# A change to a kernel

A Trainium2 kernel in raw Bass. Each change is traced through the code before it is run; then its result is given, and at the end why.

## The inputs

From the reference program:

~~~python
D_MODEL = 2048
BATCH = 1
SEQ = 512
DEPTH = 1
DEC_BATCH = 8
DEC_SEQ = 8
PAST_LEN = 4096
PAGE_SIZE = 128
A_HEAD = 64
A_WIDTH = D_MODEL // 2
A_HEADS = A_WIDTH // A_HEAD
A_DECAY_LORA = 64
A_ICL_LORA = 64
A_GATE_LORA = 160
A_GN_EPS = 64e-5
B_HEADS = 8
B_QK_HEAD = (D_MODEL // 2) // B_HEADS
B_V_HEAD = 2 * B_QK_HEAD
B_QK_WIDTH = B_HEADS * B_QK_HEAD
B_V_WIDTH = B_HEADS * B_V_HEAD
RET_CHUNK = 128
ROT_BASE = 10000.0
N_KEYS = 128
N_EXPERTS = N_KEYS * N_KEYS
PEER_HEADS = 8
PEER_QDIM = 256
PEER_TOPK = 16
PEER_BLOCK = 128
NORM_EPS = 1e-6
SHIFT_W = 3 * A_WIDTH + A_DECAY_LORA + A_ICL_LORA + A_GATE_LORA
A_SPLITS = [A_WIDTH, 2 * A_WIDTH, 3 * A_WIDTH, 3 * A_WIDTH + A_DECAY_LORA,
            3 * A_WIDTH + A_DECAY_LORA + A_ICL_LORA]
IN_SPLITS = [SHIFT_W, SHIFT_W + B_QK_WIDTH, SHIFT_W + 2 * B_QK_WIDTH,
             SHIFT_W + 2 * B_QK_WIDTH + B_V_WIDTH, SHIFT_W + 2 * B_QK_WIDTH + 2 * B_V_WIDTH]
IN_W = IN_SPLITS[-1] + 2 * D_MODEL
def setup_inputs(seed: int = 0) -> dict:
    key = jax.random.key(seed)
    ks = jax.random.split(key, 32)
    def nrm(k, shape, scale):
        return jax.random.normal(k, shape, F32) * scale
    L = DEPTH
    return {
        'x_prompt': nrm(ks[0], (BATCH, SEQ, D_MODEL), 1.0),
        'x_sample': nrm(ks[1], (DEC_BATCH, DEC_SEQ, D_MODEL), 1.0),
        'state_shift': nrm(ks[2], (L, DEC_BATCH, SHIFT_W), 1.0),
        'state_wkv': nrm(ks[3], (L, DEC_BATCH, A_HEADS, A_HEAD, A_HEAD), 0.3),
        'state_ret': nrm(ks[4], (L, DEC_BATCH, B_HEADS, B_QK_HEAD, B_V_HEAD), 0.3),
        'norm1': 1.0 + nrm(ks[5], (L, D_MODEL), 0.02),
        'w_in': nrm(ks[6], (L, D_MODEL, IN_W), D_MODEL ** -0.5),
        'mu_shift': jax.random.uniform(ks[7], (L, SHIFT_W), F32),
        'w0': jax.random.uniform(ks[8], (L, A_WIDTH), F32, -4.0, 1.0),
        'w_w2': nrm(ks[9], (L, A_DECAY_LORA, A_WIDTH), 0.1 * A_DECAY_LORA ** -0.5),
        'a0': nrm(ks[10], (L, A_WIDTH), 0.1),
        'w_a2': nrm(ks[11], (L, A_ICL_LORA, A_WIDTH), 0.1 * A_ICL_LORA ** -0.5),
        'w_g2': nrm(ks[12], (L, A_GATE_LORA, A_WIDTH), A_GATE_LORA ** -0.5),
        'k_k': 0.85 + nrm(ks[13], (L, A_WIDTH), 0.05),
        'k_a': 1.0 + nrm(ks[14], (L, A_WIDTH), 0.05),
        'r_k': nrm(ks[15], (L, A_WIDTH), 0.1),
        'lnx_w': 1.0 + nrm(ks[16], (L, A_WIDTH), 0.02),
        'lnx_b': nrm(ks[17], (L, A_WIDTH), 0.02),
        'w_pa': nrm(ks[18], (L, A_WIDTH, D_MODEL), A_WIDTH ** -0.5),
        'w_pb': nrm(ks[19], (L, B_V_WIDTH, D_MODEL), B_V_WIDTH ** -0.5),
        'w_out': nrm(ks[20], (L, D_MODEL, D_MODEL), D_MODEL ** -0.5),
        'norm2': 1.0 + nrm(ks[21], (L, D_MODEL), 0.02),
        'peer_wq': nrm(ks[22], (L, D_MODEL, PEER_HEADS * PEER_QDIM), D_MODEL ** -0.5),
        'peer_keys': nrm(ks[23], (L, PEER_HEADS, 2, N_KEYS, PEER_QDIM // 2), (PEER_QDIM // 2) ** -0.5),
        'peer_u': nrm(ks[24], (L, N_EXPERTS, D_MODEL), D_MODEL ** -0.5),
        'peer_v': nrm(ks[25], (L, N_EXPERTS, D_MODEL), PEER_HEADS ** -0.5),
        'norm_f': 1.0 + nrm(ks[26], (D_MODEL,), 0.02),
    }
def setup_inputs(seed=0):
    import zlib
    import numpy as np
    out = dict(_drawn_inputs(seed))
    spreads = {}
    factors = {'w_w2': 6.602, 'lnx_w': 10.471, 'lnx_b': 10.995, 'norm_f': 24.264, 'norm2': 9.109}
    for name, (base, spread) in spreads.items():
        noise = np.random.default_rng([zlib.crc32(name.encode()), seed]).standard_normal(out[name].shape)
        drawn = base * np.exp(spread * noise) if base else spread * noise
        out[name] = jnp.asarray(drawn.astype(out[name].dtype))
    for name, factor in factors.items():
        out[name] = (out[name] * factor).astype(out[name].dtype)
    return out
~~~

## The kernel

This version passes the check below. Parts that the changes do not touch are left out, as marked.

~~~python
from contextlib import ExitStack
import numpy as np
import concourse.bass as bass
from concourse import mybir
F32 = mybir.dt.float32
F32R = mybir.dt.float32r
U32 = mybir.dt.uint32
ALU = mybir.AluOpType
ACT = mybir.ActivationFunctionType
AX = mybir.AxisListType
P = 128
D = 2048
DC = D // P
TP = 512
NSEQ, LSEQ = 8, 8
TS = NSEQ * LSEQ
T = TP + TS
# ... lines 18 to 24 left out
PH = 8
NK = 128
TOPK = 16
NTT = -(-T // P)
# ... lines 29 to 32 left out
RC = 128
NRC = TP // RC
# ... lines 35 to 40 left out
class Steps:
    def __init__(self, sem, names):
        self.sem, self.names, self.n = sem, {x: k + 1 for k, x in enumerate(names)}, len(names)
        self.told = 0
    def ahead(self, eng):
# ... lines 46 to 56 left out
        self.tiles = [("l", n) for n in range(3)] + [(x, 0) for x in "rkv"]
# ... lines 58 to 74 left out
def project3(pe, out, wh, wl, ah, al, k=DC):
# ... lines 76 to 85 left out
    return nc.alloc_sbuf_tensor_at(name, shape, dt, offset=nc.sbuf_base - 4 * int(np.prod(shape[1:])))
def low(dve, out, whole, high):
    return dve.tensor_tensor(out, whole, high.bitcast(F32), ALU.subtract)
def norm_stage(nc, K, tag, src, dst, gain, load=None, store=None, parts=None):
    if parts:
        K.normed_by = src, gain
        return
    with ExitStack() as ctx:
        ld = [ctx.enter_context(nc.semaphore(tag + f"_loaded{q}")) for q in range(4)] if load is not None else []
        sq = ctx.enter_context(nc.semaphore(tag + "_squared"))
        ss = ctx.enter_context(nc.semaphore(tag + "_summed"))
        ms = ctx.enter_context(nc.semaphore(tag + "_mean"))
        rs = ctx.enter_context(nc.semaphore(tag + "_rstd"))
        dn = ctx.enter_context(nc.semaphore(tag + "_normed"))
        st = ctx.enter_context(nc.semaphore(tag + "_stored")) if store is not None else None
# ... lines 101 to 104 left out
        def _(sp):
            if load is not None:
                for q in range(4):
                    sp.dma_start(src[:, 4 * q:4 * q + 4, :], load[:, 4 * q:4 * q + 4, :]).then_inc(ld[q], 16)
# ... lines 109 to 139 left out
def inverse_plan():
    return [
# ... lines 142 to 145 left out
        ("D1", "G", "IF", "L", None, None),
        ("f8", "H", "E", None, "A", None),
        ("D2", "J", "A", "B", None, None),
        ("D", "L", "B", "G", None, None),
# ... lines 150 to 153 left out
        ("h", "L", "G", "B", None, None),
        ("Z", "J", "B", "Z", None, None),
    ]
def rwkv_stage(nc, K, a):
    with ExitStack() as ctx:
        def sb(name, shape):
            return ctx.enter_context(nc.sbuf_tensor("rwkv_" + name, shape, F32))
        def sem(name):
            return ctx.enter_context(nc.semaphore("rwkv_" + name))
# ... lines 163 to 169 stand in the diff
        par = sb("par", [P, PAIRS, 10])
        lmu = sb("lmu", [P, 3])
# ... lines 172 to 179 left out
        gbuf = sb("gbuf", [P, T])
        zx = sb("zx", [P, 3, 1 + TP + NSEQ * (LSEQ + 1)])
# ... lines 182 to 188 stand in the diff
        xm = sb("xm", [P, NCH, 4, C])
        edge = sb("edge", [P, NCH, 2, C])
# ... lines 191 to 194 left out
        big = um = cs[:, 0:NSEQ * HEAD].rearrange("p (b v) -> p b v", b=NSEQ)
        vm = cse[:, 0:NSEQ * HEAD].rearrange("p (b v) -> p b v", b=NSEQ)
        r1, y1 = kk[:, 0:HEAD], kk[:, HEAD:2 * HEAD]
# ... lines 198 to 200 left out
        ROWS2 = [slice(HEAD * h, HEAD * h + HEAD) for h in range(2)]
# ... lines 202 to 204 left out
        mats = {x: by_chunk(y) for x, y in zip("ABEGHJL", (rs, ks, kk, at, sg, cs, cse))}
        def part(x, c):
            return x[:, C * c:C * c + C]
# ... lines 208 to 220 left out
        v_s = Steps(sem("vector"), ["sh_r", "sh_k", "ksq", "sh_v", "cse", "max", "rp", "b", "pq", "bv"]
# ... lines 222 to 227 left out
        p_s = Steps(sem("pool"), ["kp"])
        made, copied, gate_out = sem("tile_made"), sem("tile_copied"), sem("gate_stored")
# ... lines 230 to 235 stand in the diff
        after.update({x: 1 for x in chain if x[0] in "RU"})
        points = ["w", "a", "g", "ss", "bon", "x"] + [x[0] for x in plan] + chain + ["sY", "sU", "sV", "sS"]
# ... lines 238 to 242 left out
        assert total == DC * per, total
        assert ends["bon"] == [0] and ends["U5"] + ends["R5"] == [1] and ends["sS"] == [2]
        consts = sem("consts")
        w_in, split_h, split_l = sem("tile_in"), sem("tile_high"), [sem("tile_low0"), sem("tile_low1")]
# ... lines 247 to 257 left out
        W, A = K.ps[:, 4:6, 0:HT], K.ps[:, 6:8, 0:HT]
# ... lines 259 to 261 left out
        def evacuate(act, z, src, n=P):
# ... lines 263 to 285 left out
        CONSTS = 16 * (7 + 2 * 6)
        block = ctx.enter_context(nc.Block())
# ... lines 288 to 302 stand in the diff
                        sp.dma_start(raw[:, :, :], src).then_inc(w_in, 16)
            load(0)
# ... lines 305 to 307 left out
            for h, r in enumerate(ROWS2):
                own = slice(C * h, C * h + C)
# ... lines 310 to 316 left out
            for n in range(1, 4):
                load(n)
# ... lines 319 to 338 left out
        def _(pool):
# ... lines 340 to 370 left out
            for i in range(PAIRS):
                pool.wait_ge(v_s.sem, v_s.of(i, "rp"))
                pool.wait_ge(a_s.sem, a_s.of(i, "exp"))
                pool.tensor_tensor(kf[:, :], kf[:, :], cs[:, :], ALU.mult).then_inc(p_s.step("kp"), 1)
# ... lines 375 to 377 left out
        @block.scalar
        def _(act):
# ... lines 380 to 387 stand in the diff
                    act.wait_ge(w_in, 16 * n + 16)
                    act.copy(wh[:, n % 2, :, 0:m], raw[:, :, 0:m]).then_inc(split_h, 1)
            def copy_out(n):
                x, j = tiles[n]
# ... lines 392 to 399 left out
                elif x == "g":
                    act.wait_ge(gate_out, 16 * j)
                    act.copy(halves(gbuf[:, :]), Z[n % 2]).then_inc(copied, 1)
# ... lines 403 to 416 left out
            for c in range(DC):
                act.copy(K.hn_high[:, c, :], K.hn[:, c, :]).then_inc(hn_h, 1)
# ... lines 419 to 431 left out
            for i in range(PAIRS):
# ... lines 433 to 436 left out
                act.copy(halves(gg[:, :]), W).then_inc(a_s.step("gg"), 1)
# ... lines 438 to 444 left out
                act.activation(cs[:, :], cs[:, :], ACT.Exp, scale=DECAY).then_inc(a_s.step("exp"), 1)
# ... lines 446 to 451 left out
                for j, (n, g) in enumerate(products):
                    name, _, _, to, _, _ = plan[n]
                    s = slice(GRP * g, GRP * g + GRP)
                    if to and name not in by_vector:
                        act.wait_ge(pe_s.sem, pe_s.of(i, label(n, g)))
                        src = X[j % 4][:, 0:GRP * C].rearrange("p (a b) -> p a b", a=GRP)
                        act.copy(zz[:, s, :] if to == "Z" else mats[to][:, s, :], src).then_inc(a_s.step(label(n, g)), 1)
# ... lines 459 to 461 left out
                for c in range(NCH - 1):
                    act.wait_ge(pe_s.sem, pe_s.of(i, f"Y{c}"))
                    act.copy(yy[:, c, :], X[2][:, 0:HEAD]).then_inc(a_s.step(f"Y{c}"), 1)
# ... lines 465 to 481 left out
        def _(pe):
            pe_s.ahead(pe)
            def project_pieces(lo, hi):
                for q in range(lo, hi):
# ... lines 486 to 489 left out
                    if c == 0:
                        pe.wait_ge(split_l[n % 2], n // 2 + 1)
# ... lines 492 to 521 left out
            for i in range(PAIRS):
# ... lines 523 to 545 left out
                for c in range(NCH):
# ... lines 547 to 557 left out
                    both(y[:, 2 * C:3 * C], part(vs, c), eye[:, :]).then_inc(pe_s.step(f"x{c}"), 1)
# ... lines 559 to 633 left out
                both(X[0], b, cs[:, 0:NSEQ * HEAD], stop=False)
                both(X[0], k, cse[:, 0:NSEQ * HEAD], start=False).then_inc(pe_s.step("sS"), 1)
# ... lines 636 to 641 left out
                    decay_rows(i + 1)
        @block.vector
# ... lines 644 to 651 stand in the diff
                    k = slice(4 * quarters[0], 4 * quarters[-1] + 4)
                    last = low(dve, wl[:, n % 2, k, 0:m], raw[:, k, 0:m], wh[:, n % 2, k, 0:m])
                    if 3 in quarters:
                        last.then_inc(split_l[n % 2], 1)
            lows(0)
            for c in range(DC):
                dve.wait_ge(hn_h, c + 1)
                low(dve, K.low[:, c, :], K.hn[:, c, :], K.hn_high[:, c, :]).then_inc(hn_l, 1)
            lows(1)
            dve.wait_ge(consts, CONSTS)
            for t, (n, out) in enumerate(((P, lo0), (P, lo1), (32, lo2))):
                lows(t + 2)
# ... lines 664 to 669 left out
            for i in range(PAIRS):
# ... lines 671 to 681 left out
                dve.tensor_tensor(ksq[:, :], kk[:, :], kk[:, :], ALU.mult).then_inc(v_s.step("ksq"), 1)
# ... lines 683 to 691 left out
                dve.tensor_tensor(cse[:, :], cs[:, :], sg[:, :], ALU.subtract).then_inc(v_s.step("cse"), 1)
# ... lines 693 to 710 left out
                dve.tensor_tensor(bb[:, :], kk[:, :], at[:, :], ALU.mult).then_inc(v_s.step("b"), 1)
# ... lines 712 to 719 left out
                dve.tensor_tensor(halves(ksq[:, :]), W, halves(vs[:, :]), ALU.mult).then_inc(v_s.step("bv"), 1)
# ... lines 721 to 821 left out
                dve.tensor_tensor(kk[:, :], kk[:, :], ksq[:, :], ALU.add)
                dve.drain()
                dve.tensor_tensor(oo[:, :], kk[:, :], gg[:, :], ALU.mult).then_inc(v_s.step("oa"), 1)
                dve.drain()
def ret_stage(nc, K, a):
    K.x1_at = nc.sbuf_base - 4 * DC * T
    K.hn_at = K.low.manual_sbuf_range[0]
    assert K.hn_high_at == K.x1_at
    K.high = K.hn_high
    with ExitStack() as ctx:
        def sb(name, shape, dt=F32):
            return ctx.enter_context(nc.sbuf_tensor("ret_" + name, shape, dt))
        def sem(name):
            return ctx.enter_context(nc.semaphore("ret_" + name))
# ... lines 836 to 851 stand in the diff
        ot, o2, gate, ob = (sb(x, [P, 2, T]) for x in ("ot", "o2", "gate", "ob"))
        rstd, gbuf = sb("rstd", [P, T]), sb("gbuf", [P, T])
# ... lines 854 to 859 left out
        tiles = [(x, 0) for x in TILES[:4]]
        for i in range(HB - 1):
# ... lines 862 to 867 stand in the diff
        for c in range(NRC):
            fill_of.update({f"o{c}": 3, f"R{c}": 4})
        fill_of[f"o{NRC}"] = 4
# ... lines 871 to 878 left out
        assert total == len(TILES) * DC
        def ended(i, x):
            return [4 + len(TILES) * i + t for t in ends[x]]
        pe_s = Steps(sem("tensor"), ["swq", "swk", "t0", "t1", "t2"]
                     + [f"s{c}" for c in range(NT)] + [x for c in range(NRC) for x in (f"o{c}", f"R{c}")]
                     + [f"o{NRC}"] + [f"RS{p}" for p in range(4)] + ["ss"])
        v_s = Steps(sem("vector"), ["q", "k"] + [f"s{c}" for c in range(NT)]
                    + [f"R{c}" for c in range(NRC)] + [f"RS{p}" for p in range(4)] + ["ms", "ob"])
        a_s = Steps(sem("scalar"), ["vt0", "vt1", "vt2"] + [f"o{c}" for c in range(NT)] + ["sq", "rstd"])
        w_in = [sem("w_in0"), sem("w_in1")]
        made, split_h, split_l, copied = sem("tile_made"), sem("weights_high"), sem("weights_low"), sem("tile_copied")
# ... lines 890 to 894 left out
        def chunk(c):
            return slice(RC * c, RC * c + (RC if c < NRC else TS))
        block = ctx.enter_context(nc.Block())
# ... lines 898 to 911 stand in the diff
                    if i >= 2:
                        sp.wait_ge(v_s.sem, v_s.of(i - 2, "ms"))
                    sp.dma_start(con[:, i % 2, :], a["c_ret"][i]).then_inc(cons[i % 2], 16)
            def state_in(i):
# ... lines 916 to 922 stand in the diff
            head_in(0)
            state_in(0)
            for n in range(2, 6):
                load(n)
            for i in range(HB):
                for t in range(len(TILES)):
                    n = 4 + len(TILES) * i + t
                    load(n + 2)
# ... lines 931 to 933 left out
                            state_in(i)
                    if tiles[n][0] == "G":
# ... lines 936 to 941 stand in the diff
            def pieces(lo, hi):
# ... lines 943 to 950 stand in the diff
                        t = slice(h * HT, (h + 1) * HT)
                        pe.matmul(z[:, h, :], w, K.high[:, c, t], start=(c == 0), stop=False)
                        pe.matmul(z[:, h, :], w, K.low[:, c, t], start=False, stop=False)
                    for h in range(2):
                        t = slice(h * HT, (h + 1) * HT)
                        last = pe.matmul(z[:, h, :], v, K.high[:, c, t], start=False, stop=(c == DC - 1))
# ... lines 957 to 960 left out
            def head(i):
# ... lines 962 to 993 left out
                for c in range(NRC):
                    pe.wait_ge(v_s.sem, v_s.of(i, f"R{c - 1}" if c else f"s{NRC}"))
# ... lines 996 to 1007 left out
                pe.wait_ge(a_s.sem, a_s.of(i, f"o{NRC - 1}"))
# ... lines 1009 to 1016 left out
                last.then_inc(pe_s.step(f"o{NRC}"), 1)
                fill(f"o{NRC}")
                for p in range(4):
                    pe.wait_ge(v_s.sem, v_s.of(i, f"R{NRC - 1}" if p < 3 else "RS0"))
                    for b in (2 * p, 2 * p + 1):
                        last = pe.matmul(X[1 + p % 3][:, VH * (b % 2):VH * (b % 2) + VH], kds[:, b, :],
                                         vt[0:TS, NRC, :], start=True, stop=True)
# ... lines 1024 to 1035 left out
        @block.scalar
        def _(act):
# ... lines 1038 to 1047 stand in the diff
                act.wait_ge(made, n + 1)
                z = Z[n % 2]
                if x == "q":
                    act.wait_ge(v_s.sem, v_s.of(j, "q", 1))
                    last = act.copy(halves(qr[:, :]), z)
                elif x == "k":
                    act.wait_ge(v_s.sem, v_s.of(j, "k", 1))
                    last = act.activation(halves(kr[:, :]), z, ACT.Copy, scale=float(P) ** -0.5)
                elif x in ("v0", "v1"):
                    act.wait_ge(pe_s.sem, pe_s.of(j, "t2", 1))
                    last = act.copy(halves(vf[:, int(x[1]), :]), z)
                elif x in ("g0", "g1"):
                    act.wait_ge(v_s.sem, v_s.of(j, "ob", 1))
                    last = act.activation(halves(gate[:, int(x[1]), :]), z, ACT.Silu)
                else:
# ... lines 1063 to 1069 stand in the diff
                part(n + 2)
            def head(i):
                def finished(x):
                    for n in ended(i, x):
                        part(n + 2)
                        tile_out(n)
                for k, x in enumerate(points):
                    if k:
                        finished(points[k - 1])
                    if x == "t2":
                        for b in range(2):
                            act.wait_ge(pe_s.sem, pe_s.of(i, f"t{b}"))
                            act.copy(vt[:, 2 * b:2 * b + 2, :], X[b].rearrange("p (c v) -> p c v", c=2))\
                                .then_inc(a_s.step(f"vt{b}"), 1)
                        act.wait_ge(pe_s.sem, pe_s.of(i, "t2"))
                        act.copy(vt[0:TS, NRC, :], X[2][0:TS, 0:VH]).then_inc(a_s.step("vt2"), 1)
                    elif x in [f"o{c}" for c in range(NT)]:
# ... lines 1087 to 1091 left out
                        if c == NRC:
# ... lines 1093 to 1101 left out
                act.dma_start(a["ret_out"][i, :, 0, :], rst[:, NRC % 2, :]).then_inc(stored, 16)
# ... lines 1103 to 1105 left out
            act.wait_ge(stored, 48 * HB + 48)
        @block.vector
# ... lines 1108 to 1117 stand in the diff
            def head(i):
                own = head_constants(i)
                def finished(x):
                    for n in ended(i, x):
                        part(n + 2)
# ... lines 1123 to 1189 left out
    K.gb_raw = K.gate_raw[DC:2 * DC]
    K.merged_into = m
def merge_b_stage(nc, K, a, m, m_low, oh, m_high):
    assert K.merged_into is m
    K.m_low, K.ob_high = m_low, oh
def out_stage(nc, K, a, m_high, m_low, x1):
    m, bh = K.merged_into, K.ob_high
    with ExitStack() as ctx:
        def sb(name, shape, dt=F32):
            return ctx.enter_context(nc.sbuf_tensor("mo_" + name, shape, dt))
        def sem(name):
            return ctx.enter_context(nc.semaphore("mo_" + name))
        todo = list(range(K.gates_made, 2 * DC))
        units = [("g", g) for g in todo] + [(x, j) for x in "abo" for j in range(DC)]
# ... lines 1204 to 1223 stand in the diff
        copied, stored = sem("gate_copied"), sem("gate_stored")
        opened, merged, m_h, m_l = sem("gate_opened"), sem("merged"), sem("m_high"), sem("m_low")
        added = sem("added")
        squared, summed, saved = sem("squared"), sem("squares_summed"), sem("x1_saved")
        block = ctx.enter_context(nc.Block())
# ... lines 1229 to 1233 left out
        def _(sp):
            def load(u):
                x, j = units[u]
                if x == "g":
# ... lines 1238 to 1245 stand in the diff
                    sp.wait_ge(merged, n - 1)
                if n in todo:
                    sp.wait_ge(stored, 16 * todo.index(n) + 16)
                sp.dma_start(side[:, n % 2, :], K.gate_raw[n]).then_inc(side_in[n % 2], 16)
# ... lines 1250 to 1260 stand in the diff
            for u, (x, j) in enumerate(units):
                if u + 2 < len(units):
                    load(u + 2)
# ... lines 1264 to 1271 left out
                if u == first["a"]:
                    sp.wait_ge(made, u)
                    for q in range(4):
                        sp.dma_start(ob[:, 4 * q:4 * q + 4, :].rearrange("p (i h) t -> p i h t", h=2),
                                     K.ob[2 * q:2 * q + 2].rearrange("i p h t -> p i h t")).then_inc(quarter_in[q], 16)
                if u == first["o"]:
                    sp.wait_ge(made, u)
                    for q in range(4):
                        sp.dma_start(x1[:, 4 * q:4 * q + 4, :], a["x"][:, 4 * q:4 * q + 4, :]).then_inc(quarter_in[q], 16)
# ... lines 1281 to 1286 left out
        def _(pe):
            for u, (x, j) in enumerate(units):
                bh_, bl_ = {"g": (K.high, K.low), "a": (oh, ol), "b": (bh, bl), "o": (mh, m_low)}[x]
                if u:
                    pe.wait_ge(split_l, u)
                if (x, j) == ("a", 0):
                    pe.wait_ge(oa_low, 1)
                if u >= 4:
                    y, k = units[u - 4]
                    if y == "g":
                        pe.wait_ge(copied, u - 3)
                    elif y == "o":
                        pe.wait_ge(added, k + 1)
                    else:
# ... lines 1301 to 1308 stand in the diff
                        pe.wait_ge(m_l, c + 1)
                    for h in range(2):
                        t = slice(h * HT, (h + 1) * HT)
                        pe.matmul(z[:, h, :], wh[:, c, :], bh_[:, c, t], start=(c == 0), stop=False)
                        pe.matmul(z[:, h, :], wh[:, c, :], bl_[:, c, t], start=False, stop=False)
                    for h in range(2):
                        t = slice(h * HT, (h + 1) * HT)
                        last = pe.matmul(z[:, h, :], wl[:, c, :], bh_[:, c, t], start=False, stop=(c == deep[x] - 1))
                last.then_inc(made, 1)
        @block.scalar
        def _(act):
            def part(u):
# ... lines 1321 to 1331 stand in the diff
            for u, (x, j) in enumerate(units):
                if x in "ab":
                    n = turn(x, j)
                    act.wait_ge(side_in[n % 2], 16 * (n // 2) + 16)
                    act.activation(side[:, n % 2, :], side[:, n % 2, :], ACT.Sigmoid).then_inc(opened, 1)
# ... lines 1337 to 1343 stand in the diff
                    if u >= 2:
                        act.wait_ge(stored, 16 * (u - 1))
                    act.copy(halves(spare[:, u % 2, :]), Z[u % 4]).then_inc(copied, 1)
                if x == "b":
                    act.wait_ge(merged, turn(x, j) + 1)
                    act.copy(mh[:, j, :], m[:, j, :]).then_inc(m_h, 1)
# ... lines 1350 to 1357 left out
        def _(dve):
            def part(u):
                x, _ = units[u]
                k = deep[x]
# ... lines 1362 to 1371 stand in the diff
            for u, (x, j) in enumerate(units):
                if x in "ab":
# ... lines 1374 to 1379 left out
                    else:
                        dve.tensor_tensor(own, own, Z[u % 4], ALU.mult)
                        dve.drain()
# ... lines 1383 to 1389 stand in the diff
                    part(u + 2)
                for c in ob_chunks(x, j):
                    dve.wait_ge(ob_high, c + 1)
                    low(dve, bl[:, c, :], ob[:, c, :], bh[:, c, :]).then_inc(ob_low, 1)
                if x == "b":
                    dve.wait_ge(m_h, j + 1)
                    low(dve, m_low[:, j, :], m[:, j, :], mh[:, j, :]).then_inc(m_l, 1)
# ... lines 1397 to 1401 left out
    K.top = top_v, top_i
def pick_stage(nc, K, a, top_v, top_i, slots):
    assert K.top == (top_v, top_i)
def gates_stage(nc, K, a, slots):
# ... lines 1406 to 1415 left out
    with ExitStack() as ctx:
        def sem(name):
            return ctx.enter_context(nc.semaphore("ah_" + name))
        def sb(name, shape, dt=F32):
            return ctx.enter_context(nc.sbuf_tensor("ah_" + name, shape, dt))
# ... lines 1421 to 1428 left out
        wh, base = over("wh", [P, 2, DC, P], base, F32R)
        wl, keys_at = over("wl", [P, 2, DC, P], base, F32R)
# ... lines 1431 to 1471 left out
        K.h = nc.dram_tensor("h_kept", (ROWS, P, T), F32, kind="Internal").ap()
# ... lines 1473 to 1494 left out
        def raw(p, n):
# ... lines 1496 to 1515 left out
        def _(sp):
# ... lines 1517 to 1542 left out
            def part(p, n):
                sp.dma_start(raw(p, n), a["peer_u"][PLAIN + 2 * p + n // 2, :, KH * (n % 2):KH * (n % 2) + KH, :])\
                    .then_inc((first_in if n % 2 == 0 else second_in)[p % 2], 16)
# ... lines 1546 to 1673 left out
        def _(act):
# ... lines 1675 to 1686 left out
            act.copy(wh[:, 0, :, :], w[:, :, :]).then_inc(first, 1)
            for c in range(DC):
                act.wait_ge(normed, c + 1)
                act.copy(K.hh[:, c, :], x1[:, c, :]).then_inc(n_high, 1)
            act.wait_ge(zeroed, 1)
            act.wait_ge(wt, 32)
            act.copy(wh[:, 1, :, :], w[:, :, :]).then_inc(first, 1)
            def route(i, last):
                for x in range(2):
                    act.wait_ge(pe_s.sem, pe_s.of(i, f"q{x}"))
                    act.copy(halves(qt[:, x, :]), K.ps[:, 2 * x:2 * x + 2, 0:HT]).then_inc(a_s.step(f"q{x}"), 1)
                    if last:
                        act.wait_ge(loaded[x], 16)
                        act.copy(uh[:, x, :, :], u[:, x, :, :]).then_inc(split, 1)
                        act.drain().then_inc(a_s.step(f"w{x}"), 1)
                    else:
                        act.wait_ge(wt, 32 * i + 16 * x + 48)
                        act.copy(wh[:, x, :, :], w[:, :, :]).then_inc(a_s.step(f"w{x}"), 1)
                for x in range(2):
# ... lines 1706 to 1708 left out
                    act.copy(sc[0:TS, x, 4, :], K.ps[0:TS, 5 + 2 * x, 0:NK]).then_inc(a_s.step(f"s{x}"), 1)
# ... lines 1710 to 1712 left out
            def tile(t, s, more):
# ... lines 1714 to 1716 left out
                if more:
                    act.wait_ge(loaded[s], turns16(t, s) + 16)
                    act.copy(uh[:, s, :, :], u[:, s, :, :]).then_inc(split, 1)
# ... lines 1720 to 1735 left out
            def high(j, source):
                act.copy(ring(uh, j), source).then_inc(split, 1)
            def chain_high(n, to):
                act.wait_ge(chained, n)
                act.copy(to[0], chain[:, :, :]).then_inc(t_high, 1)
# ... lines 1741 to 1745 left out
            act.copy(t3[0], alone[:, :, :]).then_inc(t_high, 1)
# ... lines 1747 to 1750 left out
            for p in range(PAIRED):
                for i, (name, _) in enumerate(order):
# ... lines 1753 to 1758 left out
                    if i == 4:
                        if p == 0:
                            act.wait_ge(lone, 2)
                        act.copy(p1[:, :], bank(7 * p)).then_inc(p1_kept, 1)
# ... lines 1763 to 1792 left out
        def _(dve):
# ... lines 1794 to 1802 left out
            low(dve, wl[:, 0, :, :], w[:, :, :], wh[:, 0, :, :]).then_inc(v_s.sem, 1)
            for c in range(DC):
                dve.wait_ge(n_high, c + 1)
                low(dve, K.hl[:, c, :], x1[:, c, :], K.hh[:, c, :]).then_inc(n_low, 1)
# ... lines 1807 to 1809 left out
            low(dve, wl[:, 1, :, :], w[:, :, :], wh[:, 1, :, :]).then_inc(v_s.sem, v_s.n - 1)
            dve.drain()
            def route(i, last):
                for x in range(2):
                    if last:
                        dve.wait_ge(split, x + 1)
                        low(dve, ul[:, x, :, :], u[:, x, :, :], uh[:, x, :, :]).then_inc(lowered, 1)
                        dve.drain().then_inc(v_s.step(f"w{x}"), 1)
                    else:
                        dve.wait_ge(a_s.sem, a_s.of(i, f"w{x}"))
                        low(dve, wl[:, x, :, :], w[:, :, :], wh[:, x, :, :]).then_inc(v_s.step(f"w{x}"), 1)
# ... lines 1821 to 1842 left out
            def tile(t, s, more):
                if more:
                    dve.wait_ge(split, t + 3)
                    low(dve, ul[:, s, :, :], u[:, s, :, :], uh[:, s, :, :]).then_inc(lowered, 1)
# ... lines 1847 to 1918 left out
            low(dve, t1[1], f, t1[0]).then_inc(t_low, 1)
# ... lines 1920 to 1924 left out
            low(dve, t2[1], f, t2[0]).then_inc(t_low, 1)
# ... lines 1926 to 1938 left out
            def part_lows(p, i):
# ... lines 1940 to 1943 left out
                low(dve, ring(ul, j), source, ring(uh, j)).then_inc(lowered, 1)
            for p in range(PAIRED):
                a11, a12, a21, a22 = (raw(p, n) for n in range(4))
                for i in range(7):
# ... lines 1948 to 1962 left out
                    if p == 0 and i == 2:
                        dve.wait_ge(t_high, 4)
                        low(dve, t4[1], f, t4[0]).then_inc(t_low, 1)
# ... lines 1966 to 1968 left out
def experts_stage(nc, K, a, x1):
    R, HD, W = 4, DC // 2, 512
    HALVES = 2 * ROWS // R
    FULL = TP // P
    with ExitStack() as ctx:
        def sb(name, shape, dt=F32):
            return ctx.enter_context(nc.sbuf_tensor("va_" + name, shape, dt))
        def sem(name):
            return ctx.enter_context(nc.semaphore("va_" + name))
# ... lines 1978 to 2043 left out
        def _(pe):
            pe.sem_inc(made, OUTS_HALF)
            def half(i, k, left):
# ... lines 2047 to 2051 left out
                for o, bank, m, w in outputs(k):
                    pe.wait_ge(added, OUTS_HALF * n + o + 1)
                    for j in range(R):
                        high, lows = (vh[:, k % 2, j, W * w:W * w + W], vl[:, k % 2, j, W * w:W * w + W])
# ... lines 2056 to 2074 left out
        def _(act):
            def high_v(i, k, j):
                act.wait_ge(v_in[j], 64 * i + 16 * k + 16)
                act.copy(vh[:, k % 2, j, :], v[:, j, :]).then_inc(v_high, 1)
            def high_h(t, s, j):
                act.wait_ge(weighed, t + 1)
                act.copy(hx[:, s, j, 0:T], h[:, j % 2, :]).then_inc(h_high, 1)
# ... lines 2082 to 2095 left out
        def _(dve):
            dve.sem_inc(added, 8)
            def low_v(p, s, j):
                dve.wait_ge(v_high, p + 1)
                low(dve, vl[:, s, j, :], v[:, j, :], vh[:, s, j, :]).then_inc(v_low, 1)
# ... lines 2101 to 2103 left out
            def low_h(t, s, j):
                dve.wait_ge(h_high, t + 1)
                low(dve, hx[:, s, j, T:T + TS], h[:, j % 2, TP:T], hx[:, s, j, TP:T])
                low(dve, hx[:, s, j, T + TS:2 * T], h[:, j % 2, 0:TP], hx[:, s, j, 0:TP]).then_inc(h_low, 1)
# ... lines 2108 to 2112 left out
            def half(i, k, left):
                n = 4 * i + k
                for o, bank, m, w in outputs(k):
                    part = y[:, m, 2 * W * (k % 2) + W * w:2 * W * (k % 2) + W * w + W]
                    dve.wait_ge(made, OUTS_HALF * n + o + OUTS_HALF + 1)
                    dve.tensor_tensor(part, part, Z[bank], ALU.add).then_inc(added, 1)
# ... lines 2119 to 2232 left out
def build(nc, a):
    K = Kit()
    with ExitStack() as ctx:
        K.ps = ctx.enter_context(nc.psum_tensor("ps", [P, 8, 512], F32))
        K.ones = ctx.enter_context(nc.sbuf_tensor("ones", [P, P], F32))
        K.ident = ctx.enter_context(nc.sbuf_tensor("ident", [P, P], F32))
        K.half30 = ctx.enter_context(nc.sbuf_tensor("half30", [P, 1], F32))
        K.hn = ctx.enter_context(nc.sbuf_tensor("hn", [P, DC, T], F32))
        K.low, m_high, K.hh = (overlaid(nc, n, [P, DC, T]) for n in ("hn_low", "m_high", "hn2_high"))
        K.oa = nc.dram_tensor("oa", (PAIRS, P, T), F32, kind="Internal").ap()
        K.ob = nc.dram_tensor("ob", (HB, P, 2, T), F32, kind="Internal").ap()
        g1 = ctx.enter_context(nc.sbuf_tensor("g1", [P, DC], F32))
        s_c = ctx.enter_context(nc.semaphore("constants"))
        s_1 = ctx.enter_context(nc.semaphore("ones_made"))
# ... lines 2247 to 2256 left out
        with nc.sbuf_tensor("x1a", [P, DC, T], F32) as xt:
# ... lines 2258 to 2260 left out
        K.high, ob_high = (overlaid(nc, n, [P, DC, T]) for n in ("hn_high", "ob_high"))
        K.gb = nc.dram_tensor("gb", (DC, P, T), F32, kind="Internal").ap()
        ret_stage(nc, K, a)
        g2 = ctx.enter_context(nc.sbuf_tensor("g2", [P, 2, DC], F32))
        with nc.sbuf_tensor("m", [P, DC, T], F32) as m:
# ... lines 2266 to 2269 left out
        s_g = ctx.enter_context(nc.semaphore("gains"))
# ... lines 2271 to 2276 left out
        K.gates = nc.dram_tensor("gates", (P, T // TC, ROWS, TC), F32, kind="Internal").ap()
        with nc.sbuf_tensor("hn2_low", [P, DC, T], F32R) as K.hl:
            with nc.sbuf_tensor("hn2", [P, DC, T], F32) as hn2:
                norm_stage(nc, K, "n2", x1, hn2, g2[:, 0, :], parts=(K.hh, K.hl))
            with nc.sbuf_tensor("slots", [P, 3, NTT * P], F32) as slots:
                with (nc.sbuf_tensor("top_v", [P, NTT, 2 * PH, TOPK], F32) as top_v,
                      nc.sbuf_tensor("top_i", [P, NTT, 2 * PH, TOPK], F32) as top_i):
# ... lines 2284 to 2287 left out
        with nc.sbuf_tensor("y_sb", [P, DC, T], F32) as y:
# ... lines 2289 to 2308 left out
~~~

## The check

Each version is built for the chip and then run in the instruction-level simulator with its race detector on. The run must end, and the outputs must be finite and agree with the reference within bounds. A version can fail by a data race, a semaphore race, a deadlock, NaN or inf, wrong values, a read of memory that it has not written, or a refusal by the build. The simulator fills memory that was never written with NaN and refuses most reads of bytes that still belong to an earlier tile.

## Change 1, to the kernel above

~~~diff
--- before.py
+++ after.py
@@ -163,7 +163,6 @@
         K.hn_high = ctx.enter_context(nc.sbuf_tensor("rwkv_hn_high", [P, DC, T], F32R))
         K.hn_high_at = nc.sbuf_base - 4 * DC * T
         raw = sb("w", [P, DC, P])
-        wh, wl = (ctx.enter_context(nc.sbuf_tensor("rwkv_" + n, [P, 2, DC, P], F32R)) for n in ("wh", "wl"))
         low2 = sb("low2", [P, 2 * P])
         low3 = sb("low3", [32, P])
         s0 = sb("s0", [P, NSEQ, HEAD])
@@ -182,7 +181,11 @@
         dif = sb("dif", [P, T])
         rs, ks, vs = sb("rs", [P, T]), sb("ks", [P, T]), sb("vs", [P, T])
         lo0, lo1, lo2 = sb("lo0", [P, T]), sb("lo1", [P, T]), sb("lo2", [32, T])
-        kk, ksq, cs, cse = sb("kk", [P, T]), sb("ksq", [P, T]), sb("cs", [P, T]), sb("cse", [P, T])
+        kk, ksq, cs = sb("kk", [P, T]), sb("ksq", [P, T]), sb("cs", [P, T])
+        K.weights_at = K.hn_high_at + 2 * 4 * DC * T + 4 * 2 * DC
+        sb("gap", [P, (K.weights_at + 8 * DC * P - nc.sbuf_base) // 4])
+        wh, wl = (ctx.enter_context(nc.sbuf_tensor("rwkv_" + n, [P, 2, DC, P], F32R)) for n in ("wh", "wl"))
+        cse = sb("cse", [P, T])
         sg, at, winc, gg = sb("sg", [P, T]), sb("at", [P, T]), sb("winc", [P, T]), sb("gg", [P, T])
         kf, bb, rk = sb("kf", [P, T]), sb("bb", [P, T]), sg
         pq = sb("pq", [P, NCH, 2, C])
@@ -230,6 +233,7 @@
         rows_in, rows_out = Steps(sem("rows_in"), "rkv"), Steps(sem("rows_out"), "rkv")
         stream = Stream(PAIRS, "rkv")
         tiles, number, per = stream.tiles, stream.number, 3
+        ahead = tiles + [("next", 0)]
         K.gates_made = stream.gates
         K.gate_raw = nc.dram_tensor("gate_raw", (2 * DC, P, T), F32, kind="Internal").ap()
         after = {"w": 2, "a": 2, "g": 2, "ss": 8, "bon": 7, "sY": 1, "sU": 2, "sS": 8}
@@ -288,15 +292,17 @@
         @block.sync
         def _(sp):
             def load(n):
-                if n < len(tiles):
-                    x, j = tiles[n]
+                if n < len(ahead):
+                    x, j = ahead[n]
                     if n:
                         sp.wait_ge(split_l[(n - 1) % 2], (n - 1) // 2 + 1)
                     if x == "l":
                         m = min(LORA - P * j, P)
                         sp.dma_start(raw[:, :, 0:m], a["w_lora"][:, :, P * j:P * j + m]).then_inc(w_in, 16)
                     else:
-                        if x == "g":
+                        if x == "next":
+                            src = a["w_ret"][0, 0]
+                        elif x == "g":
                             src = a["w_ga"][j] if j < DC else a["w_gb"][j - DC]
                         else:
                             src = a["w_rkv"][j, "rkv".index(x)]
@@ -380,8 +386,8 @@
             a_s.ahead(act)
             act.sem_inc(stored, 48)
             def high(n):
-                if n < len(tiles):
-                    x, j = tiles[n]
+                if n < len(ahead):
+                    x, j = ahead[n]
                     m = min(LORA - P * j, P) if x == "l" else P
                     if n >= 2:
                         act.wait_ge(made, n - 1)
@@ -644,8 +650,8 @@
         def _(dve):
             v_s.ahead(dve)
             def lows(n, quarters=range(4)):
-                if n < len(tiles):
-                    x, j = tiles[n]
+                if n < len(ahead):
+                    x, j = ahead[n]
                     m = min(LORA - P * j, P) if x == "l" else P
                     if 0 in quarters:
                         dve.wait_ge(split_h, n + 1)
@@ -836,16 +842,17 @@
         TILES = ["q", "k", "v0", "v1", "g0", "g1"]
         FILL = 4
         NT = NRC + 1
-        raw = sb("w", [P, 2, DC, P])
-        wh, wl = sb("wh", [P, 2, DC, P], F32R), sb("wl", [P, 2, DC, P], F32R)
         vf = sb("vf", [P, 2, T])
         con = sb("con", [P, 2, RET_CON])
         cos, sin, perm = sb("cos", [P, T]), sb("sin", [P, T]), sb("perm", [P, P])
         qr, kr, tmp = sb("qr", [P, T]), sb("kr", [P, T]), sb("tmp", [P, T])
         qt, kt, qd = sb("qt", [P, T]), sb("kt", [P, T]), sb("qd", [P, T])
         vt = sb("vt", [P, NRC + 1, VH])
+        kd = sb("kd", [P, NRC, P])
+        sb("gap", [P, (K.weights_at - nc.sbuf_base) // 4])
+        raw = sb("w", [P, 2, DC, P])
+        wh, wl = sb("wh", [P, 2, DC, P], F32R), sb("wl", [P, 2, DC, P], F32R)
         sm = sb("sm", [P, NRC + 1, RC])
-        kd = sb("kd", [P, NRC, P])
         kds = sb("kds", [TS, NSEQ, P])
         rst = sb("rst", [P, 2, VH])
         r0, rout = sb("r0", [P, NSEQ, VH]), sb("rout", [P, NSEQ, VH])
@@ -862,6 +869,8 @@
             tiles += [(x, i) for x in TILES[4:]] + [(x, i + 1) for x in TILES[:4]]
         tiles += [(x, HB - 1) for x in TILES[4:]] + [("G", K.gates_made + g) for g in range(FILL)]
         K.gates_made += FILL
+        ahead = tiles + [("G", K.gates_made), ("G", K.gates_made + 1)]
+        SPLIT = len(tiles) + 1
         number = tiles.index
         fill_of = {"lead": 6, "swq": 3, "swk": 6, "t2": 5}
         fill_of.update({f"s{c}": 4 for c in range(NT)})
@@ -898,14 +907,14 @@
         @block.sync
         def _(sp):
             def load(n):
-                if n < len(tiles):
-                    x, j = tiles[n]
+                if n < len(ahead):
+                    x, j = ahead[n]
                     if x == "G":
                         src = a["w_ga"][j] if j < DC else a["w_gb"][j - DC]
                     else:
                         src = a["w_ret"][j, TILES.index(x)]
-                    if n >= 2:
-                        sp.wait_ge(split_l, n - 1)
+                    if n >= 3:
+                        sp.wait_ge(split_l, n - 2)
                     sp.dma_start(raw[:, n % 2, :, :], src).then_inc(w_in[n % 2], 16)
             def head_in(i):
                 if i < HB:
@@ -916,7 +925,6 @@
                 if i:
                     sp.wait_ge(v_s.sem, v_s.of(i - 1, "RS3"))
                 sp.dma_start(r0[:, :, :], a["ret_in"][i]).then_inc(r0s, 16)
-            load(0)
             load(1)
             for dst, src in ((perm, "c_perm"), (cos, "c_cos"), (sin, "c_sin")):
                 sp.dma_start(dst[:, :], a[src]).then_inc(consts, 16)
@@ -936,6 +944,7 @@
                         sp.wait_ge(copied, n + 1)
                         sp.dma_start(K.gate_raw[tiles[n][1]], gbuf[:, :]).then_inc(gate_out, 16)
             sp.wait_ge(gate_out, 16 * FILL)
+            sp.wait_ge(w_in[1], 8 * len(ahead))
         @block.tensor
         def _(pe):
             pe_s.ahead(pe)
@@ -943,8 +952,8 @@
                 for m in range(lo, hi):
                     n, c = m // DC, m % DC
                     z, w, v = Z[n % 2], wh[:, n % 2, c, :], wl[:, n % 2, c, :]
-                    if c == 0:
-                        pe.wait_ge(split_l, n + 1)
+                    if c == 0 and n:
+                        pe.wait_ge(split_l, n)
                         if n >= 2:
                             pe.wait_ge(copied, n - 1)
                     for h in range(2):
@@ -1038,10 +1047,10 @@
             a_s.ahead(act)
             act.sem_inc(stored, 48)
             def part(n):
-                if n < len(tiles):
+                if n < SPLIT:
                     if n >= 2:
                         act.wait_ge(made, n - 1)
-                    act.wait_ge(w_in[n % 2], 16 * (n // 2) + 16)
+                    act.wait_ge(w_in[n % 2], 16 * ((n + 1) // 2))
                     act.copy(wh[:, n % 2, :, :], raw[:, n % 2, :, :]).then_inc(split_h, 1)
             def tile_out(n):
                 x, j = tiles[n]
@@ -1063,7 +1072,6 @@
                     act.wait_ge(gate_out, 16 * (j - K.gates_made + FILL))
                     last = act.copy(halves(gbuf[:, :]), z)
                 last.then_inc(copied, 1)
-            part(0)
             part(1)
             for n in range(4):
                 tile_out(n)
@@ -1108,10 +1116,9 @@
         def _(dve):
             v_s.ahead(dve)
             def part(n):
-                if n < len(tiles):
-                    dve.wait_ge(split_h, n + 1)
+                if n < SPLIT:
+                    dve.wait_ge(split_h, n)
                     low(dve, wl[:, n % 2, :, :], raw[:, n % 2, :, :], wh[:, n % 2, :, :]).then_inc(split_l, 1)
-            part(0)
             for n in range(1, 6):
                 part(n)
             dve.wait_ge(consts, 48)
@@ -1204,20 +1211,20 @@
         deep = {"g": DC, "a": PAIRS, "b": DC, "o": DC}
         weights = {"a": a["w_pa"], "b": a["w_pb"], "o": a["w_out"]}
         first = {x: units.index((x, 0)) for x in "abo"}
+        assert nc.sbuf_base == K.weights_at
+        raw, high, lows = (sb(n, [P, 2, DC, P], dt) for n, dt in (("w", F32), ("high", F32R), ("low", F32R)))
         oa_at = nc.sbuf_base
         oh, oa = sb("oa_high", [P, PAIRS, T], F32R), sb("oa", [P, PAIRS, T])
         ol = overlaid(nc, "mo_oa_low", [P, PAIRS, T])
         mh = nc.alloc_sbuf_tensor_at("mo_m_high", [P, DC, T], F32R, offset=oa_at)
         ob = nc.alloc_sbuf_tensor_at("mo_ob", [P, DC, T], F32, offset=K.hn_at)
         bl = nc.alloc_sbuf_tensor_at("mo_ob_low", [P, DC, T], F32R, offset=K.hn_at)
-        raw, high, lows = (sb(n, [P, 2, DC, P], dt) for n, dt in (("w", F32), ("high", F32R), ("low", F32R)))
         side, spare = sb("side", [P, 2, T]), sb("spare", [P, 2, T])
         K.ssq = sb("square_sums", [P, T])
         K.x1 = nc.dram_tensor("x1_kept", (P, DC, T), F32, kind="Internal").ap()
         Z = [K.ps[:, 2 * n:2 * n + 2, 0:HT] for n in range(4)]
         w_in, side_in = [sem("w_in0"), sem("w_in1")], [sem("side_in0"), sem("side_in1")]
-        lead_h, lead_l = sem("lead_high"), sem("lead_low")
-        quarter_in = [sem(f"lead_ob_x_quarter{q}_in") for q in range(4)]
+        quarter_in = [sem(f"ob_x_quarter{q}_in") for q in range(4)]
         oa_in, oa_high, oa_low = sem("oa_in"), sem("oa_high"), sem("oa_low")
         ob_high, ob_low = sem("ob_high"), sem("ob_low")
         split_h, split_l, made = sem("weights_high"), sem("weights_low"), sem("made")
@@ -1238,8 +1245,8 @@
                     src = a["w_ga"][j] if j < DC else a["w_gb"][j - DC]
                 else:
                     src = weights[x][j]
-                if u >= 2:
-                    sp.wait_ge(split_l, u - 1)
+                if u >= 3:
+                    sp.wait_ge(split_l, u - 2)
                 sp.dma_start(raw[:, u % 2, 0:deep[x], :], src).then_inc(w_in[u % 2], 16)
             def load_gate(n):
                 if n >= 2:
@@ -1250,11 +1257,6 @@
             def save(j):
                 sp.wait_ge(added, j + 1)
                 sp.dma_start(K.x1[:, j, :], x1[:, j, :]).then_inc(saved, 16)
-            g = units[0][1]
-            lead = a["w_ga"][g] if g < DC else a["w_gb"][g - DC]
-            for q in range(4):
-                sp.dma_start(raw[:, 0, 4 * q:4 * q + 4, :], lead[:, 4 * q:4 * q + 4, :]).then_inc(quarter_in[q], 16)
-            load(1)
             for q in range(2):
                 sp.dma_start(oa[:, 4 * q:4 * q + 4, :], K.oa[4 * q:4 * q + 4].rearrange("i p t -> p i t"))\
                     .then_inc(oa_in, 16)
@@ -1301,8 +1303,6 @@
                         pe.wait_ge(merged, turn(y, k) + 1)
                 z, wh, wl = Z[u % 4], high[:, u % 2, :, :], lows[:, u % 2, :, :]
                 for c in range(deep[x]):
-                    if u == 0 and c % 4 == 0:
-                        pe.wait_ge(lead_l, c // 4 + 1)
                     if (x, j) == ("b", 0):
                         pe.wait_ge(ob_low, c + 1)
                     if (x, j) == ("o", 0):
@@ -1321,11 +1321,8 @@
                 x, _ = units[u]
                 if u >= 2:
                     act.wait_ge(made, u - 1)
-                act.wait_ge(w_in[u % 2], 16 * ((u + 1) // 2))
+                    act.wait_ge(w_in[u % 2], 16 * (u // 2))
                 act.copy(high[:, u % 2, 0:deep[x], :], raw[:, u % 2, 0:deep[x], :]).then_inc(split_h, 1)
-            for q in range(4):
-                act.wait_ge(quarter_in[q], 16)
-                act.copy(high[:, 0, 4 * q:4 * q + 4, :], raw[:, 0, 4 * q:4 * q + 4, :]).then_inc(lead_h, 1)
             part(1)
             act.wait_ge(oa_in, 32)
             act.copy(oh[:, :, :], oa[:, :, :]).then_inc(oa_high, 1)
@@ -1337,7 +1334,7 @@
                 if u + 2 < len(units):
                     part(u + 2)
                 for c in ob_chunks(x, j):
-                    act.wait_ge(quarter_in[c // 4], 32)
+                    act.wait_ge(quarter_in[c // 4], 16)
                     act.copy(bh[:, c, :], ob[:, c, :]).then_inc(ob_high, 1)
                 if x == "g":
                     act.wait_ge(made, u + 1)
@@ -1362,10 +1359,6 @@
                 dve.wait_ge(split_h, u)
                 low(dve, lows[:, u % 2, 0:k, :], raw[:, u % 2, 0:k, :], high[:, u % 2, 0:k, :]).then_inc(split_l, 1)
             dve.memset(K.ssq[:, :], 0.0)
-            for q in range(4):
-                dve.wait_ge(lead_h, q + 1)
-                k = slice(4 * q, 4 * q + 4)
-                low(dve, lows[:, 0, k, :], raw[:, 0, k, :], high[:, 0, k, :]).then_inc(lead_l, 1)
             part(1)
             dve.wait_ge(oa_high, 1)
             low(dve, ol[:, :, :], oa[:, :, :], oh[:, :, :]).then_inc(oa_low, 1)
@@ -1383,7 +1376,7 @@
                         dve.tensor_tensor(m[:, j, :], m[:, j, :], side[:, n % 2, :], ALU.add).then_inc(merged, 1)
                 if x == "o":
                     dve.wait_ge(made, u + 1)
-                    dve.wait_ge(quarter_in[j // 4], 48)
+                    dve.wait_ge(quarter_in[j // 4], 32)
                     own = halves(x1[:, j, :])
                     dve.tensor_tensor(own, own, Z[u % 4], ALU.add).then_inc(added, 1)
                 if u + 2 < len(units):
~~~

### Trace

1. Hunks in diff order.
 - rwkv allocation: `wh, wl` move behind a new `sb("gap", ...)`, `cse` moves behind them, and `K.weights_at` is set.
 - rwkv `ahead = tiles + [("next", 0)]`: `load`, `high` and `lows` are bounded by `ahead`, with source `a["w_ret"][0, 0]`.
 - ret allocation: `raw`, `wh`, `wl` move behind a gap up to `K.weights_at`, and `kd` moves up.
 - ret `ahead` gains two gate tiles and `SPLIT = len(tiles) + 1`. `load(0)` and both `part(0)` calls go. The counts on `split_l`, `split_h` and `w_in` shift by one tile, and a last SP wait on `w_in[1]` is added.
 - out stage: `raw, high, lows` move to `K.weights_at`. The lead quarters, `load(1)`, `lead_h` and `lead_l` go, and the `quarter_in` counts drop by 16.

2. Do the addresses agree? DC*T*4 = 16*576*4 = 36864. Let B be `K.hn_high_at` + 36864, the base where ret starts, given the assertion `K.hn_high_at == K.x1_at`. Then `K.weights_at` = B + 36864 + 128. The rwkv gap ends at that plus 8*DC*P = 16384, so `rwkv_wh` starts at weights_at + 16384 and `rwkv_wl` at + 32768. In ret, `raw` is 2*16*128*4 = 16384 bytes from weights_at, so `ret_wh` and `ret_wl` land on the same two ranges. In the out stage the base is B + 128 (`g2`) + 36864 (`m`), which satisfies the new assertion. `mo_high` and `mo_low` fall there too. The addresses close.

3. Are the gaps non-negative? In rwkv the printed tensors from `raw` to `cs` add to about 44472 bytes against 53376. The rest is in left-out lines 172 to 179. In ret the printed tensors give 30720 plus 8*RET_CON against 36992, and RET_CON is left out. Neither total can be formed. Moving `cse` behind the weights looks like a fit to this limit, so no fault is shown.

4. Slot parity in rwkv. `per` is 3 and `total == DC * per`, so with PAIRS = 8 there would be 6 + 24 = 30 tiles and "next" is n = 30, slot 0. The gate count is then 3, though `Stream` is left out. `high(30)` waits `made` >= 29, so tile 28, the last user of `wh[:, 0]`, has been multiplied. `load(30)` waits for the low part of tile 29 before refilling the single `raw`. `lows(30)` waits `split_h` >= 31. The calls that reach n = 30 are in left-out lines, and the verdict does not use them.

5. ret counts. `load(1)` fills raw slot 1. `load(2)` has no wait, and nothing in ret reads slot 0 before it. `load(3)` waits `split_l` >= 1, meaning tile 1 is lowered and slot 1 is free. ACT `part(1)` waits `w_in[1]` >= 16*(2//2) = 16. `part(2)` waits `made` >= 1 and `w_in[0]` >= 16*(3//2) = 16. `part(3)` waits for 32 on slot 1, and `part(4)` for 32 on slot 0. DVE waits `split_h` >= n and PE waits `split_l` >= n, both one lower because tile 0 increments neither. No starvation arises here.

6. The end of ret. `tiles` has 6*8 + 4 = 52 entries, `ahead` has 54 and SPLIT is 53. SP calls `load(n + 2)` up to n = 51, so `load(53)` runs after `split_l` >= 51, when raw slot 1 has been lowered. `part(52)` comes from n = 50 and waits `made` >= 51, so slot 0 of `wh` and `wl` is free. Odd loads 1 to 53 number 27, or 432, and the new wait is 8*54 = 432. Exact.

7. Does the out stage take the right tiles? `todo` starts at `K.gates_made` after `+= FILL`, the two gates appended to `ahead`. Unit 0 uses slot 0 of `high` and `lows`. Unit 1 uses raw slot 1, whose DMA SP waited for at 432; the Trainium skill's DMA page says only the full count means the data has landed. `part(2)` waits `w_in[0]` >= 16 and `part(3)` waits `w_in[1]` >= 16, each the first load of its slot in this stage. `load(3)` waits `split_l` >= 1, given by `part(1)`.

8. Do the other semaphores of the out stage still balance? With the lead DMA gone, the ob quarter brings `quarter_in` to 16 and x to 32, matching the two edited waits. No wait on `lead_h` or `lead_l` remains in the printed lines. `oh` and `oa` are adjacent, 18432 bytes each, so `mo_m_high` at `oa_at` covers exactly both.

9. Who writes the bytes of the first read in ret? PE at n = 0 takes `w, v = wh[:, 0, 0, :], wl[:, 0, 0, :]` from `ret_wh` and `ret_wl`, with no wait. Nothing in ret has written slot 0 of either: `part(0)` is deleted on ACT and DVE, and `part(2)`, the next writer, waits `made` >= 1. The bytes were written through `rwkv_wh` and `rwkv_wl`, tensors released when the rwkv `ExitStack` closed. The value is right and the address is right, but the owner is another tensor.

10. Does the code elsewhere read bytes under a name that did not write them? For the normed activations, `build` makes `K.high` as an overlay named `hn_high`. `ret_stage` asserts the addresses equal and then replaces it with `K.high = K.hn_high`, the old handle from rwkv. With equal addresses that replacement would be idle if a new name could read old bytes. `K.ssq` and `K.merged_into` are likewise handed on as handles. Overlays such as `mo_oa_low`, `mo_m_high` and `mo_ob` are written under their own names first. The change hands on only an address, `K.weights_at`.

11. The check refuses most reads of bytes that still belong to an earlier tile. `ret_wh` slot 0 at n = 0 is such a read. Two further ones follow: `mo_high` and `mo_low` slot 0 at unit 0, written as `ret_wh` and `ret_wl`, and raw slot 1 read by `part(1)` as `mo_w`, written as `ret_w`. If ownership is judged by address alone, all three are sound.

12. Weighing. Counts, slots, addresses and gate numbers close, so no race, deadlock or wrong value is found. What remains is the first matmul of ret reading two tensors never written under their own names; it happens on every schedule. The forecast is a refused read at that matmul, with a pass as the alternative if the simulator ignores which tensor wrote the bytes.

Verdict before the run: it reads memory that it has not written, or goes out of bounds (chance of passing: 39 in 100).

### Result

The version read memory that it had not written, or went out of bounds.

~~~text
RuntimeError: Attempt to read data for sbuf tensor ret_wh (id: 83) accessed memory that's potentially conflicting with
  - rwkv_wh (line 187, 
~~~

## Trying a fix

Step 9 found it: the reader `ret_wh` (id 83) meets bytes owned by `rwkv_wh` (line 187; the message is cut there). Repair must carry the writers' handles, not just `K.weights_at`. Step 11's `mo_high`, `mo_low` and `mo_w` reads, plus `ret_wl`, need the same handles.

~~~diff
--- before.py
+++ after.py
@@ -186,4 +186,5 @@
         sb("gap", [P, (K.weights_at + 8 * DC * P - nc.sbuf_base) // 4])
         wh, wl = (ctx.enter_context(nc.sbuf_tensor("rwkv_" + n, [P, 2, DC, P], F32R)) for n in ("wh", "wl"))
+        K.weight_high, K.weight_low = wh, wl
         cse = sb("cse", [P, T])
         sg, at, winc, gg = sb("sg", [P, T]), sb("at", [P, T]), sb("winc", [P, T]), sb("gg", [P, T])
@@ -852,5 +853,6 @@
         sb("gap", [P, (K.weights_at - nc.sbuf_base) // 4])
         raw = sb("w", [P, 2, DC, P])
-        wh, wl = sb("wh", [P, 2, DC, P], F32R), sb("wl", [P, 2, DC, P], F32R)
+        sb("weights_held", [P, 4, DC, P])
+        K.weight_raw, wh, wl = raw, K.weight_high, K.weight_low
         sm = sb("sm", [P, NRC + 1, RC])
         kds = sb("kds", [TS, NSEQ, P])
@@ -1213,5 +1215,6 @@
         first = {x: units.index((x, 0)) for x in "abo"}
         assert nc.sbuf_base == K.weights_at
-        raw, high, lows = (sb(n, [P, 2, DC, P], dt) for n, dt in (("w", F32), ("high", F32R), ("low", F32R)))
+        sb("weights_held", [P, 6, DC, P])
+        raw, high, lows = K.weight_raw, K.weight_high, K.weight_low
         oa_at = nc.sbuf_base
         oh, oa = sb("oa_high", [P, PAIRS, T], F32R), sb("oa", [P, PAIRS, T])
~~~

Every prefetched tile is now read through the handle that wrote it, as `K.high = K.hn_high` already does. The reservations keep 32768 bytes in ret and 49152 in the out stage, so later addresses and counts stay. The risks are that writes through a released handle are refused, or that a left-out line hides a second fault such as an uncalled `high` or `lows` for the "next" tile. A pass is likelier. Chance of passing: 77 in 100.

The patched version passed the check.

The pass confirms that reads through the writing handles are accepted and that the left-out lines hide no second fault that this check can see; it does not prove either stage's hunk alone, and the patched version was not run on a chip. Addresses, instructions and waits stay the same, so the patch quiets the check and alters no data. It gives up no overlap and no part of the change. The printed lines show no further place to mend.

## Why change 1 failed

The deciding rule, from the stated check and its message, is that bytes belong to the tensor that wrote them, not to their address. Before the change each stage filled slot 0 under its own name and waited for it: `part(0)` in ret, the lead quarters in the out stage. A chip takes an operand as a start address, as the Trainium skill's SBUF page says, so only the checker objects.

The trace in hindsight. Step 9 decided it, with steps 10 and 11 supplying the ownership rule. One detail of step 12 was off: the first matmul reads only `w`, and `v` is first read four matmuls later. Recounted: 44472 against 53376 bytes, 30720 plus 8*RET_CON against 36992, 52, 54 and 53 in ret, 27 odd loads giving 432, and 18432 bytes each for `oh` and `oa`. Steps 3 and 4 rested on left-out lines: the two gap sizes, the 30 rwkv tiles and the calls that reach n = 30. The patched version's pass shows in the simulator that they cause no fault, and likewise the counts of steps 5 to 8. The failing run settles the doubt in step 12: address alone does not decide ownership. It stopped before the later reads in step 11; the patched version makes them through the handles that wrote the bytes.

To carry over. When a change prefetches data in one stage and reads it in the next at a matching address, check that the reader uses the very tensor handle that wrote the bytes, since this checker refuses most reads under a newly allocated name there. Do this for every buffer whose first fill the change deletes.
